# A change to a kernel

A Trainium2 kernel in raw Bass. Each change is traced through the code before it is run; then its result is given, and at the end why.

## The inputs

From the reference program:

~~~python
D_MODEL = 1024
BATCH = 1
SEQ = 512
DEPTH = 1
D_MIX = 2 * D_MODEL
D_CONV = D_MIX // 2
D_LRU = D_MIX - D_CONV
CONV_GROUPS = 8
LRU_HEADS = 8
LRU_HEAD_DIM = D_LRU // LRU_HEADS
CONV_KERNEL = 31
SHORT_CONV = 4
LRU_C = 8.0
D_IN = 3 * D_CONV + 2 * D_LRU
EPS = 1e-6
N_META = 16
GRID_W = 64
Q_BLOCK = 128
ROPE_THETA = 10000.0
MLA_HEADS = 4
Q_LORA = 256
KV_LORA = 128
NOPE_DIM = 128
ROPE_DIM = 64
V_DIM = 128
QK_DIM = NOPE_DIM + ROPE_DIM
GQA_HEADS = 4
GQA_KV_HEADS = 2
GQA_DIM = 128
AXIAL_HALF = GQA_DIM // 2
MLA_WIDTH = MLA_HEADS * V_DIM
GQA_WIDTH = GQA_HEADS * GQA_DIM
MIX_WIDTH = MLA_WIDTH + GQA_WIDTH
IN_SPLITS = (Q_LORA, KV_LORA, ROPE_DIM, GQA_HEADS * GQA_DIM, GQA_KV_HEADS * GQA_DIM, GQA_KV_HEADS * GQA_DIM)
IN_COLS = sum(IN_SPLITS)
IN_OFFSETS = tuple(int(o) for o in np.cumsum(IN_SPLITS)[:-1])
N_EXPERTS = 32
TOP_K = 4
D_FF = D_MODEL
SWIGLU_LIMIT = 7.0
SWIGLU_ALPHA = 1.702
RMS_EPS = 1e-6
LN_EPS = 1e-5
DEEPNORM_ALPHA = (2.0 * DEPTH) ** 0.25
def setup_inputs(seed=0):
    out = dict(first_inputs(seed))
    for name, value in second_inputs(seed + 1).items():
        if name != "x":
            out[name + "_2"] = value
    return out
def setup_inputs(seed=0):
    import zlib
    import numpy as np
    out = dict(_drawn_inputs(seed))
    spreads = {}
    factors = {'dw_b': 4.444,
     'cln_b': 6.888,
     'pw2_b': 3.803,
     'br': 8.0,
     'bi': 4.67,
     'g_q_a_2': 4.67,
     'g_q_gqa_2': 5.606,
     'g_k_gqa_2': 5.089,
     'b_router_2': 3.538,
     'b_gate_up_2': 8.0,
     'b_down_2': 6.41,
     'ln2_b_2': 2.853}
    for name, (base, spread) in spreads.items():
        noise = np.random.default_rng([zlib.crc32(name.encode()), seed]).standard_normal(out[name].shape)
        drawn = base * np.exp(spread * noise) if base else spread * noise
        out[name] = __import__('jax').numpy.asarray(drawn.astype(out[name].dtype))
    for name, factor in factors.items():
        out[name] = (out[name] * factor).astype(out[name].dtype)
    return out
~~~

## The kernel

This version passes the check below. Parts that the changes do not touch are left out, as marked.

~~~python
from contextlib import ExitStack
import math
import concourse.bass as bass
from concourse import mybir
F32 = mybir.dt.float32
F32R = mybir.dt.float32r
I32 = mybir.dt.int32
U32 = mybir.dt.uint32
ALU = mybir.AluOpType
ACT = mybir.ActivationFunctionType
AX = mybir.AxisListType
P = 128
D = 1024
KD = D // P
T = 512
TC = T // P
META = 16
# ... lines 18 to 24 left out
E = 32
TOPK = 4
HM = 4
NOPE, ROPE = 128, 64
LIMIT = 7.0
# ... lines 30 to 35 stand in the diff
                  ("br", 8), ("bi", 8), ("lam", 8), ("dw_b", 8), ("sc_w", 8 * STAPS), ("dw_w", 8 * TAPS),
                  ("g_q_a", 2), ("g_kv_a", 1), ("g_o", 8)):
# ... lines 38 to 42 left out
for _name, _n in (("ident", P), ("ones", P), ("mean", P), ("before", P), ("iota", P), ("over_e", 96), ("over_t", 96),
                  ("dst", 16), ("part1", 1), ("tok", TC), ("eps6", 1), ("eps5", 1), ("hln2", 1), ("tiny", 1), ("one", 1)):
# ... lines 45 to 47 left out
ROWS = {"gate_b": 0, "final_g": 1024, "ln_emb_g": 2048, "ln_emb_b": 3072, "ln1_g": 4096, "ln1_b": 5120, "g_qk": 6144,
        "b_router": 6400, "ln2_g": 6432, "ln2_b": 7456}
NROWS = 8480
RING1 = 3
TILE = 2048
# ... lines 53 to 67 left out
SLOTS = 6
# ... lines 69 to 75 left out
ADDED = [sum(max(x - 1, 0) for x in FIRST_TAPS[:j]) for j in range(9)]
class Steps:
    def __init__(self, eng, sem):
        self.eng, self.sem, self.n = eng, sem, 0
    def go(self, ins):
        self.n += 1
        ins.then_inc(self.sem, 1)
    def wait(self):
        self.eng.wait_ge(self.sem, self.n)
    def link(self, ins):
# ... lines 86 to 91 stand in the diff
            if name not in sems:
                sems[name] = ctx.enter_context(nc.semaphore(name))
            return sems[name]
        def sb(name, shape, dt=F32):
            return ctx.enter_context(nc.sbuf_tensor(name, shape, dt))
        ps = ctx.enter_context(nc.psum_tensor("ps", [P, 8, 512], F32))
        ring = sb("ring", [P, RING1, TILE])
        chan = sb("chan", [P, NCHAN])
        const = sb("const", [P, NCONST])
        qk_rows = sb("qk_rows", [P, 2 * P + E])
        small = sb("small", [P, 512])
        split = sb("split", [P, 2, SPLITS, D], F32R)
        xTs = sb("xTs", [P, 2, KD, P], F32R)
        aTs = sb("aTs", [P, 2, KD, P], F32R)
        ARENA = 29760
        R_FROM, R_TO = 2048, 27552
# ... lines 108 to 114 stand in the diff
        def ch(name, k=0, n=1):
            o = CHAN[name][0] + k
            return chan[:, o:o + n]
        def cst(name, lo=0, hi=None, p=P):
            o, n = CONST[name]
            return const[0:p, o + lo:o + (n if hi is None else hi)]
        class Area:
            def __init__(self, at=0):
                self.at = at
            def take(self, *shape, of=None):
                n = math.prod(shape)
                assert self.at + n <= ARENA, (self.at, n)
                v = arena[:, self.at:self.at + n] if of is None else of[:, self.at - R_FROM:self.at - R_FROM + n]
                self.at += n
                if len(shape) == 2:
                    v = v.rearrange("p (a b) -> p a b", b=shape[1])
                if len(shape) == 3:
                    v = v.rearrange("p (a b c) -> p a b c", b=shape[1], c=shape[2])
                return v
        m1 = Area()
        hT = m1.take(KD, T)
        v = m1.take(KD, T + TAPS - 1)
        vc = m1.take(KD, T)
        ylru = m1.take(KD, T)
        sgt = m1.take(2, T)
        lxb = m1.take(2, T + STAPS - 1)
        xs = m1.take(2, T)
        lsil = m1.take(2, T)
        lru = m1.take(4, T)
        gates_w = m1.take(2 * KD, P)
        hT_rest = m1.take(4, T, of=arena_r)
# ... lines 146 to 151 stand in the diff
            return [x[:, k, :] for k in range(x.shape[1])]
        AT_V, AT_VC = KD * T, KD * T + KD * (T + TAPS - 1)
# ... lines 154 to 158 left out
        gate1 = Area(AT_SGT).take(D)
        rows1 = Area(AT_LRU + 4 * T).take(3, D)
# ... lines 161 to 206 left out
        m3 = Area(0)
        xe = m3.take(D)
        ysb = m3.take(D)
# ... lines 210 to 213 left out
        posm = m3.take(TC, E)
        assert m3.at <= AT_H - KD * E
        ext = Area(after_h).take(SLOTS - RING1, TILE)
        m3 = Area(after_h + (SLOTS - RING1) * TILE)
        ln_rows = m3.take(2, D)
        bdown_raw = m3.take(D)
        bdown = m3.take(D, of=arena_r)
        gT = m3.take(T, of=arena_r)
        mk = m3.take(TC * TOPK, E)
        mkt = m3.take(TC * TOPK, E)
        routed = m3.take(TC, E)
        gm4 = m3.take(TC, P)
        gmat = gm4[:, :, 0:E]
        logit = m3.take(TC, E)
        flags = m3.take(E, 3)
        fsum = m3.take(96)
        feq = m3.take(96)
        ftmp = m3.take(96)
        evb = m3.take(2, P)
        elist = m3.take(ITEMS)
# ... lines 234 to 239 stand in the diff
        ybuf = [ext[:, q // 2, (q % 2) * D:(q % 2 + 1) * D] for q in range(TC)]
        bgu_raw = m3.take(2 * D)
        cols = {}
        used = [0]
        def col(name, n=None):
            if name not in cols:
                cols[name] = (used[0], n)
                used[0] += n
                assert used[0] <= 512
# ... lines 249 to 260 left out
        nv0, gsum = col("nv0", TC), col("gsum", TC)
        ev, tv = col("ev", 1), col("tv", 1)
# ... lines 263 to 272 stand in the diff
            return P if t < TC else META
        BANK_QN = [4 + j for j in range(HM)]
        ONE = cst("one")
        IDENT = cst("ident")
# ... lines 277 to 308 left out
        AT_A, AT_B, AT_C, AT_QP = 0, LC, LC + TC, 2 * LC + TC
# ... lines 310 to 360 left out
        def wait_alone(eng, sem, value):
            eng.wait_ge(sig("list_ready"), 1)
            eng.wait_ge(sem, value)
            eng.wait_ge(sig("list_ready"), 2)
        block = ctx.enter_context(nc.Block())
        @block.sync
        def _(sp):
# ... lines 368 to 371 left out
            def load(n, dst, src):
                if n >= RING1:
                    sp.wait_ge(*last_use(n - RING1))
                sp.dma_start(dst, src).then_inc(tile_ready[n % RING1], 16)
# ... lines 376 to 417 left out
            sp.wait_ge(sig("list_ready"), 3)
            n_items = sp.value_load(nint[0:1, 0:1], min_val=E, max_val=E + 16)
            with sp.Fori(1, n_items) as i:
                e = sp.value_load(eint[0:1, bass.ds(i, 1)], min_val=0, max_val=E - 1)
                for j in range(EXPERT_TILES):
                    before = (i - 1) if j < SLOTS else i
                    wait_alone(sp, sig("lo_ready"), sp.to_reg(before * PAIRS + (LEAD + (j - SLOTS) % EXPERT_TILES + 1)))
                    expert_tile(j, e)
            wait_alone(sp, sig("scattered"), n_items * 16 + 16)
            for t in range(TC):
                sp.dma_start(ybuf[t], y_dram[t * P:(t + 1) * P, :]).then_inc(sig(f"y{t}_in"), 16)
# ... lines 429 to 436 left out
        def _(pool):
# ... lines 438 to 455 left out
            for k in range(KD):
                G.tensor_scalar(crep[:, k, :], cst("ones"), c_act[:, k:k + 1], None, ALU.mult).then_inc(sig("crep"), 1)
# ... lines 458 to 463 stand in the diff
                    pool.wait_ge(sig("tap_made"), MADE[j] + q + 1)
# ... lines 465 to 470 stand in the diff
            pool.wait_ge(sig("pw2_ready"), 2 * N_PW2)
            pool.dma_start(rows1.rearrange("p a b -> p (a b)"),
                           a["rows"][:, ROWS["final_g"]:ROWS["final_g"] + 3 * D].partition_broadcast(P)).then_inc(sig("rows1_in"), 16)
            pool.dma_start(h[0:META, TC, :], a["meta_tokens_2"][:, :]).then_inc(sig("meta_in"), 16)
            def load_rows(dst, name, n, signal):
                pool.dma_start(dst, a["rows"][:, ROWS[name]:ROWS[name] + n].partition_broadcast(P)).then_inc(signal, 16)
            pool.wait_ge(sig("h_ready"), LC)
            pool.dma_start(tab[:, 0:TC, :], a["tab"][0:T, :].rearrange("(t p) n -> p t n", p=P)).then_inc(sig("tab_in"), 16)
            pool.dma_start(tab[0:META, TC, :], a["tab"][T:L, :]).then_inc(sig("tab_in"), 16)
# ... lines 480 to 487 stand in the diff
            pool.wait_ge(sig("pads_zero"), 3)
# ... lines 489 to 492 left out
            nc.gpsimd.memset(gm4[:, :, 3 * E:], 0.0).then_inc(sig("pads_zero"), 1)
            pool.wait_ge(sig("pads_zero"), 5)
            nc.gpsimd.memset(xe, 0.0).then_inc(sig("pads_zero"), 1)
# ... lines 496 to 509 stand in the diff
            for c in range(TC):
                pool.wait_ge(sig("acc"), 2 * (c + 1))
# ... lines 512 to 538 stand in the diff
        @block.tensor
        def _(pe):
# ... lines 541 to 561 left out
            def attention(pe):
                mm = nc.tensor.matmul
                def scores(u):
# ... lines 565 to 569 left out
                    for lo, hi, bb in ((0, T, b), (T, L, b + 1)):
                        dst = ps[:, bb, 0:hi - lo]
# ... lines 572 to 615 left out
            def item_index():
                for c in range(TC):
                    i = mm(ps[:, 4, 0:2], oh[:, c, :], dcur[:, c, :], start=(c == 0), stop=(c == TC - 1))
                i.then_inc(sig("idx_ps"), 1)
# ... lines 620 to 623 left out
            def experts(pe):
                for c in range(TC):
                    pe.wait_ge(sig("masks"), c + 1)
                    for cc in range(c + 1):
                        mm(ps[:, 3, c * E:(c + 1) * E], cst("before") if cc == c else cst("ones"), routed[:, cc, :],
                           start=(cc == 0), stop=(cc == c))
                for c in range(TC):
                    i = mm(ps[:, 3, TC * E:(TC + 1) * E], cst("ones"), routed[:, c, :], start=(c == 0), stop=(c == TC - 1))
                i.then_inc(sig("lists_ps"), 1)
                pe.wait_ge(sig("oh_ready"), 1)
                item_index()
                pe.wait_ge(sig("over_ready"), 2)
                for q in range(2):
                    i = mm(ps[:, 3, q * E:(q + 1) * E], evb[0:E, q, :], cst("ident", 0, E, E), start=True, stop=True)
                i.then_inc(sig("lists_ps"), 1)
                pe.wait_ge(sig("masks"), TC + 2)
                for c in range(TC):
                    i = nc.tensor.transpose(ps[:, 5, c * P:(c + 1) * P], gm4[:, c, :], IDENT)
# ... lines 642 to 648 stand in the diff
                    for q in range(2):
                        mm(ps[:, BIAS_BANK[2 * (c % 2) + q], :], gT[:, c * P:(c + 1) * P], bdown[:, q * 512:(q + 1) * 512],
                           start=True, stop=True).then_inc(sig("bdown_ps"), 1)
                pe.wait_ge(sig("gathered"), 16)
                nc.tensor.transpose(ps[:, 7, 0:P], xe[:, 0:P], IDENT).then_inc(sig("hi_used"), SPLITS)
                nc.tensor.transpose(ps[:, 7, 0:P], xe[:, 0:P], IDENT).then_inc(sig("lo_used"), SPLITS // 2)
                turn(xe[:, 0:512], 7).then_inc(sig("xt_ps"), 1)
                turn(xe[:, 512:1024], 1).then_inc(sig("xt_ps"), 1)
                pe.wait_ge(sig("acc"), 2 * TC)
                pe.wait_ge(sig("list_ready"), 3)
                n_items = pe.value_load(nint[0:1, 0:1], min_val=E, max_val=E + 16)
                with pe.Fori(0, n_items) as i:
# ... lines 661 to 665 left out
                    def pair(p, banks, lhs, k, start, stop):
# ... lines 667 to 675 left out
                    for half in range(2):
                        pe.wait_ge(sig("lin_ready"), i * 2 + (half + 1))
                        for p in range(4):
                            if p == 1:
                                if half == 0:
                                    pe.wait_ge(sig("eo_ready"), i + 1)
                                for q in range(2):
                                    mm(ps[:, 2 * half + q, :], eo[:], bgu[:, half * D + q * 512:half * D + (q + 1) * 512], start=False, stop=False)
                            if half == 1 and p == 2:
# ... lines 685 to 696 stand in the diff
                        if p == 1:
                            pe.wait_ge(sig("act_ready"), i * 2 + 2)
                            turn(actv[:, 512:1024], 6).then_inc(sig("at_ps"), 1)
                            pe.wait_ge(sig("gathered"), i * 16 + 32)
                            turn(xe[:, 0:512], 7).then_inc(sig("xt_ps"), 1)
                            turn(xe[:, 512:1024], 1).then_inc(sig("xt_ps"), 1)
                        if p == 2:
                            pe.wait_ge(sig("at_lo"), i * 2 + 4)
                        pair(8 + p, 4, aTs, 2 * p, p == 0, p == 3)
            pe.wait_ge(sig("const_in"), 16)
            for kk in range(KD):
                pe.wait_ge(sig("xsq"), kk + 1)
                mm(ps[:, 4, :], cst("mean"), rep[:, kk % 2, :], start=(kk == 0), stop=(kk == KD - 1)).then_inc(sig("xsq_summed"), 1)
# ... lines 710 to 729 left out
            for n in range(N_IN):
                if n >= 2:
                    pe.wait_ge(sig("u_taken"), n - 1)
                dst = [ps[:, 2 * (n % 2) + half, :] for half in range(2)]
# ... lines 734 to 804 left out
            def turn_h(i):
# ... lines 806 to 814 left out
                for k in range(KD):
                    dst = ps[:, b, k * META:(k + 1) * META] if t == TC else ps[:, b + k // 4, (k % 4) * P:(k % 4 + 1) * P]
# ... lines 817 to 990 left out
        def _(act):
# ... lines 992 to 1007 left out
            def lru_act(j):
# ... lines 1009 to 1021 left out
                st.wait()
# ... lines 1023 to 1026 left out
                A(r, r, ACT.Exp, scale=0.5, bias=cst("hln2")).then_inc(sig("mult"), 1)
# ... lines 1028 to 1057 left out
            for n in range(18):
# ... lines 1059 to 1063 left out
                if n < KD:
                    for q in range(FIRST_TAPS[n]):
# ... lines 1066 to 1069 left out
                        else:
                            at = ADDED[n] + q - 1
                            if at >= 4:
                                act.wait_ge(sig("tap_added"), at - 3)
                            A(tap_out[:, at % 4, :], src, ACT.Copy, scale=w).then_inc(sig("tap_made"), 1)
# ... lines 1075 to 1246 left out
            def mix_high(i):
# ... lines 1248 to 1253 left out
                dst = split[:, 0, 2 * (n % 2):2 * (n % 2) + 2, :].rearrange("p a b -> p (a b)")
# ... lines 1255 to 1306 left out
            for t in range(TC):
                act.wait_ge(sig("best"), t + 1)
                A(gates[:, t, :], v8[:, t, 0:TOPK], ACT.Exp, bias=nv0[:, t:t + 1], accum_out=gsum[:, t:t + 1]).then_inc(sig("gate_exp"), 1)
            act.wait_ge(sig("lists_ps"), 3)
            A(gT, ps[:, 5, :], ACT.Copy).then_inc(sig("gT"), 1)
            def high(x, q, bank, signal):
                A(x[:, 0, 4 * q:4 * q + 4, :], ps[:, bank, :].rearrange("p (k n) -> p k n", k=4), ACT.Copy).then_inc(signal, 1)
            for q in range(2):
                act.wait_ge(sig("xt_ps"), q + 1)
                high(xTs, q, 7 - 6 * q, sig("xt_hi"))
            act.wait_ge(sig("list_ready"), 3)
            act.wait_ge(sig("gate_exp"), TC)
            A(unused, ONE, ACT.Sigmoid)
# ... lines 1320 to 1326 stand in the diff
                    for c in range(lo, hi):
                        if c % 2 == 0:
# ... lines 1329 to 1352 left out
                for q in range(2):
                    act.wait_ge(sig("xt_ps"), i * 2 + 3 + q)
# ... lines 1355 to 1366 left out
        def _(dve):
# ... lines 1368 to 1398 left out
            def one_tap(j, bank):
# ... lines 1400 to 1405 left out
                dst = ps[:, 4 + j % 4, :] if in_bank[j] else vc[:, j, :]
# ... lines 1407 to 1431 left out
            def weights_low(s):
# ... lines 1433 to 1436 left out
                V.tensor_tensor(lo[:, c_], tile(ring_tile(s))[:, c_], hi[:, c_], ALU.subtract).then_inc(sig("w_lo"), 1)
            def lru_vec(j):
                r, ig, s, al = (lru[:, q, :] for q in range(4))
                dve.wait_ge(sig("logs"), j + 1)
                V.tensor_tensor(r, r, s, ALU.subtract).then_inc(sig("logd"), 1)
# ... lines 1442 to 1451 left out
            for k in range(KD):
                dve.wait_ge(sig("hT_hi"), k + 1)
# ... lines 1454 to 1459 stand in the diff
                    dve.wait_ge(sig("u_ready"), 2 * n + 2)
                    dve.wait_ge(sig("u_sig"), n + 1)
# ... lines 1462 to 1466 left out
                elif n < 16:
# ... lines 1468 to 1473 left out
                    at = 0
                    for q in range(1, STAPS):
                        if q >= 2:
                            conv_taps(1)
                            dve.wait_ge(sig("dve_step"), at)
                        i = V.scalar_tensor_tensor(x_, lxb[:, j % 2, q:q + T], ch("sc_w", j * STAPS + q), x_, ALU.mult, ALU.add)
                        if q < STAPS - 1:
                            st.go(i)
                            at = st.n
# ... lines 1483 to 1488 left out
                else:
# ... lines 1490 to 1496 left out
                    if n == 19:
                        dve.wait_ge(sig("mod_cols"), 2)
                        for k in range(KD):
                            V.tensor_tensor(vc[:, k, :], vc[:, k, :], ps[:, 4, :], ALU.subtract).then_inc(sig("v_pass"), 1)
# ... lines 1501 to 1508 left out
                        for k in range(KD):
                            dve.wait_ge(sig("v_act"), 2 * KD + k + 1)
                            V.tensor_tensor(vc_lo[k], vc[:, k, :], vc_hi[k], ALU.subtract).then_inc(sig("v_pass"), 1)
# ... lines 1512 to 1516 left out
                    st.wait()
            weights_low(1)
            for k in range(4, KD):
                dve.wait_ge(sig("parts_hi"), k - 3)
                V.tensor_tensor(ylru_lo[k], ylru[:, k, :], ylru_hi[k], ALU.subtract).then_inc(sig("parts"), 1)
# ... lines 1522 to 1526 left out
            for n in range(N_PW2):
# ... lines 1528 to 1530 left out
                for m in (2 * n, 2 * n + 1):
                    dve.wait_ge(sig("parts_hi"), 4 + m + 1)
                    V.tensor_tensor(scs_lo[m], scs[:, m, :], scs_hi[m], ALU.subtract).then_inc(sig("parts"), 1)
                weights_low(n + 2)
            for k in range(4):
                dve.wait_ge(sig("parts_hi"), 4 + KD + k + 1)
                V.tensor_tensor(ylru_lo[k], ylru[:, k, :], ylru_hi[k], ALU.subtract).then_inc(sig("parts"), 1)
# ... lines 1538 to 1552 left out
            def norm_stats(t):
# ... lines 1554 to 1563 left out
                st.wait()
# ... lines 1565 to 1578 left out
            def h_low(i):
                t = ORDER[i]
                for q in range(2):
                    dve.wait_ge(sig("hT2"), max(2 * i + q + 1, 2))
                    V.tensor_tensor(hz[t][:, 1, 4 * q:4 * q + 4, :], turned_h(i, q), hz[t][:, 0, 4 * q:4 * q + 4, :], ALU.subtract).then_inc(sig("hT_lo"), 1)
# ... lines 1584 to 1603 left out
            def z_sums(unit):
                g, t = Z_UNITS[unit]
                r = rows_of(t)
                z, n_, at = ((zA, 3, 0), (zB, 4, 3), (zC, 2, 7))[g]
# ... lines 1608 to 1621 left out
            def rotate(dst1, dst2, x1, x2_, cos, sin, t1, t2, signal=None):
# ... lines 1623 to 1630 left out
                else:
                    i.then_inc(signal, 1)
# ... lines 1633 to 1646 left out
            def rotate_heads(unit):
                g, t = Z_UNITS[unit]
                r = rows_of(t)
                z, n_, at, col0, first, two = ((zB, 4, 0, 0, AT_B, 2), (zC, 2, 4, P, AT_C, 4))[g - 1]
# ... lines 1651 to 1655 left out
                st.wait()
# ... lines 1657 to 1721 left out
            def mix_low(i):
# ... lines 1723 to 1728 left out
                V.scalar_tensor_tensor(split[:, 1, s_, :].rearrange("p a b -> p (a b)")[:, c_], tile(T_O + n)[:, c_], ch("g_o", 4 * (n // 2) + kk),
                                       split[:, 0, s_, :].rearrange("p a b -> p (a b)")[:, c_], ALU.mult, ALU.subtract).then_inc(sig("w_lo"), 1)
# ... lines 1731 to 1736 left out
            def oT_low(t):
                for q in range(2):
                    dve.wait_ge(sig("oT"), 2 * t + q + 1)
                    V.tensor_tensor(oT[t][:, 1, 4 * q:4 * q + 4, :], ps[:, TURN_BANK[t] + q, :].rearrange("p (k n) -> p k n", k=4),
                                    oT[t][:, 0, 4 * q:4 * q + 4, :], ALU.subtract).then_inc(sig("oT_lo"), 1)
# ... lines 1742 to 1759 left out
            V.tensor_tensor(bgu[E:2 * E, :], bgu_raw[E:2 * E, :], bgu[E:2 * E, :], ALU.subtract).then_inc(sig("bgu_lo"), 1)
            V.tensor_tensor(bdown[2 * E:3 * E, :], bdown_raw[2 * E:3 * E, :], bdown[2 * E:3 * E, :], ALU.subtract).then_inc(sig("bgu_lo"), 1)
            for i in range(12, 16):
                mix_low(i)
            def h1_norm(t):
                dve.wait_ge(sig("o_used"), t + 3)
                for half in range(2):
                    c_ = slice(half * 512, (half + 1) * 512)
                    st.go(V.scalar_tensor_tensor(h1[:, t, c_], h[:, t, c_], ALPHA, ps[:, OUT_BANK[t] + half, :], ALU.mult, ALU.add))
                st.wait()
                for q in range(2):
                    st.go(V.bn_stats(bn_part[:, t, 6 * q:6 * q + 6], h1[:, t, q * 512:(q + 1) * 512]))
# ... lines 1772 to 1778 stand in the diff
                V.scalar_tensor_tensor(h1[:, t, :], h1[:, t, :], ln_rstd[:, t:t + 1], ln_rows[:, 1, :], ALU.mult, ALU.add).then_inc(sig("h1_ready"), 1)
            def spread(x, n):
                return x.rearrange("p (m o) -> p m o", o=1).to_broadcast([P, x.shape[1], n])
            def over_k(x, n):
                return x.rearrange("p (t k) e -> p t e k", t=n)
            def choose(t):
                k_ = slice(TOPK * t, TOPK * (t + 1))
# ... lines 1786 to 1790 left out
                st.link(V.tensor_copy(if4[:, k_], i8[:, t, 0:TOPK]))
                st.link(V.tensor_tensor(mk[:, k_, :], cst("iota", 0, E).rearrange("p (o e) -> p o e", o=1).to_broadcast([P, TOPK, E]),
                                        spread(if4[:, k_], E), ALU.is_equal))
                V.tensor_reduce(routed[:, t:t + 1, :], over_k(mk[:, k_, :], 1), AX.X, ALU.add).then_inc(sig("masks"), 1)
# ... lines 1795 to 1800 left out
            st.link(V.tensor_tensor(gates, gates, spread(gsum, TOPK), ALU.mult))
            st.link(V.tensor_tensor(mkt, mk, spread(gates.rearrange("p t k -> p (t k)"), E), ALU.mult))
            V.tensor_reduce(gmat, over_k(mkt, TC), AX.X, ALU.add).then_inc(sig("masks"), 1)
            dve.wait_ge(sig("lists_ps"), 1)
            dve.wait_ge(sig("masks"), TC + 1)
            st.go(V.tensor_scalar(dcur[:, :, 0], cst("tok"), -NONE, None, ALU.add))
            st.link(V.scalar_tensor_tensor(posm.rearrange("p t e -> p (t e)"), ps[:, 3, 0:TC * E], 1.0, routed.rearrange("p t e -> p (t e)"), ALU.add, ALU.mult))
            st.link(V.tensor_scalar(posm, posm, -1.0, None, ALU.add))
            def slots_of(m, s):
                s.go(V.tensor_copy(cur.rearrange("p (t o) -> p t o", o=1), posm[:, :, m:m + 1]))
                s.link(V.tensor_copy(dcur[:, :, 1:2], gm4[:, :, m:m + 1]))
# ... lines 1812 to 1821 stand in the diff
            slots_of(0, st)
            one_hot()
            st.go(V.memset(top, LIMIT))
            st.go(V.memset(sig_top, SWALPHA * LIMIT))
            for t in range(3):
# ... lines 1827 to 1834 stand in the diff
            st.link(V.tensor_tensor(ftmp, feq, cst("over_e"), ALU.mult))
            st.link(V.tensor_reduce(ev, ftmp, AX.X, ALU.add))
            st.link(V.tensor_tensor(ftmp, feq, cst("over_t"), ALU.mult))
            st.link(V.tensor_reduce(tv, ftmp, AX.X, ALU.add))
            st.link(V.tensor_scalar(tv, tv, NONE, None, ALU.add))
            for q, x in enumerate((ev, tv)):
                V.tensor_scalar(evb[:, q, :], cst("ones"), x, None, ALU.mult).then_inc(sig("over_ready"), 1)
            V.tensor_copy(gm4[:, :, E:3 * E].rearrange("p t (o e) -> p t o e", o=2),
                          gmat.rearrange("p t (o e) -> p t o e", o=1).to_broadcast([P, TC, 2, E])).then_inc(sig("masks"), 1)
            st.go(V.tensor_copy(elist[:, 0:E], cst("iota", 0, E)))
            st.go(V.memset(tlist[:, 0:E], 0.0))
            dve.wait_ge(sig("lists_ps"), 2)
            st.go(V.tensor_copy(elist[:, E:2 * E], ps[:, 3, 0:E]))
            V.tensor_copy(tlist[:, E:2 * E], ps[:, 3, E:2 * E]).then_inc(sig("list_ready"), 1)
# ... lines 1849 to 1854 stand in the diff
            for c in range(TC):
                for q in range(2):
                    dve.wait_ge(sig("bdown_ps"), 2 * c + q + 1)
                    x = h1[:, c, q * 512:(q + 1) * 512]
# ... lines 1859 to 1871 stand in the diff
                low(xTs, q, 7 - 6 * q, sig("xt_lo"))
            dve.wait_ge(sig("lin_ready"), 2)
            dve.wait_ge(sig("at_lo"), 2)
            n_items = dve.value_load(nint[0:1, 0:1], min_val=E, max_val=E + 16)
            with dve.Fori(0, n_items) as i:
                def split_low(p):
# ... lines 1878 to 1880 left out
                    V.tensor_tensor(split[:, 1, s_, :].rearrange("p a b -> p (a b)"), chunk_pair(p),
                                    split[:, 0, s_, :].rearrange("p a b -> p (a b)"), ALU.subtract).then_inc(sig("lo_ready"), 1)
# ... lines 1883 to 1890 left out
                def activation(half):
                    a_ = actv[:, half * 512:(half + 1) * 512]
                    dve.wait_ge(sig("lin_ready"), i * 2 + (half + 3))
# ... lines 1894 to 1916 stand in the diff
                split_low(8)
                clip_linear(1)
# ... lines 1919 to 1923 left out
                split_low(10)
                for q in range(2):
# ... lines 1926 to 1932 stand in the diff
                    st.go(V.bn_stats(bn_part[:, t, 6 * q:6 * q + 6], ybuf[t][:, q * 512:(q + 1) * 512]))
                st.wait()
# ... lines 1935 to 1939 left out
            def last_gain(t):
                dve.wait_ge(sig("ln2_normed"), t + 1)
                st.link(V.tensor_tensor(ybuf[t], ybuf[t], ln_rows[:, 0, :], ALU.mult))
            last_stats(0)
            for t in range(TC):
# ... lines 1945 to 1948 left out
                if t < TC - 1:
                    V.tensor_tensor(ybuf[t], ybuf[t], ln_rows[:, 1, :], ALU.add).then_inc(sig("out_ready"), 1)
            for q in range(2):
                x = ybuf[TC - 1][:, q * 512:(q + 1) * 512]
                V.tensor_tensor(x, x, ln_rows[:, 1, q * 512:(q + 1) * 512], ALU.add).then_inc(sig("out_ready"), 1)
# ... lines 1954 to 1989 left out
def kernel(**inputs):
# ... lines 1991 to 2021 left out
    h1_dram = nc.dram_tensor("h1_rows", (T, D), F32, kind="Internal").ap()
    y_dram = nc.dram_tensor("y_rows", (TOPK * T, D), F32, kind="Internal").ap()
# ... lines 2024 to 2027 left out
~~~

## The check

Each version is built for the chip and then run in the instruction-level simulator with its race detector on. The run must end, and the outputs must be finite and agree with the reference within bounds. A version can fail by a data race, a semaphore race, a deadlock, NaN or inf, wrong values, a read of memory that it has not written, or a refusal by the build. The simulator fills memory that was never written with NaN and refuses most reads of bytes that still belong to an earlier tile.

## Change 1, to the kernel above

~~~diff
--- before.py
+++ after.py
@@ -30,6 +30,7 @@
 SWALPHA = 1.702
 NONE = 4096.0
 ITEMS = 64
+BLOCKS = E * 4
 CHAN = {}
 _at = 0
 for _name, _n in (("c", 8), ("norm_g", 8), ("mod_b", 16), ("cln_g", 8), ("cln_b", 8), ("pw2_b", 8), ("sc_b", 8),
@@ -86,6 +87,8 @@
         self.go(ins)
         self.wait()
 def program(nc, a, out, h1_dram, y_dram):
+    slot_rows = nc.dram_tensor("slot_rows", (P * BLOCKS, 2), F32, kind="Internal").ap()
+    slot_blocks = slot_rows.rearrange("(p b) w -> p b w", b=BLOCKS)
     with ExitStack() as ctx:
         sems = {}
         def sig(name):
@@ -108,7 +111,14 @@
         with nc.sbuf_tensor("arena_head", [P, R_FROM], F32):
             with nc.sbuf_tensor("arena_r", [P, R_TO - R_FROM], F32R) as arena_r:
                 pass
+        FILL_AT = ARENA - 842
+        with nc.sbuf_tensor("fill_head", [P, FILL_AT], F32):
+            with nc.sbuf_tensor("fill_i", [P, 2 * BLOCKS], I32) as fill_i:
+                pass
         arena = sb("arena", [P, ARENA])
+        with nc.sbuf_tensor("slots_i", [P, 36], I32) as slots_i:
+            pass
+        slots = sb("slots", [P, 36])
         bgu = sb("bgu", [P, 2 * D], F32R)
         eo = sb("eo", [P, P], F32R)
         hTm = sb("hTm", [P, 2, KD, META], F32R)
@@ -146,6 +156,8 @@
         mod_acc = lru.rearrange("p a b -> p (a b)")
         rep = m1.take(2, T)
         crep = m1.take(KD, P)
+        assert m1.at <= FILL_AT
+        fill = arena[:, FILL_AT:FILL_AT + 2 * BLOCKS].rearrange("p (b w) -> p b w", w=2)
         scs = Area(KD * T).take(KD, T)
         tap_out = ylru[:, 4:KD, :]
         def halves(x):
@@ -234,6 +246,8 @@
         tlist = m3.take(ITEMS)
         v8 = m3.take(TC, 8)
         if4 = m3.take(TC * TOPK)
+        place, over = m3.take(TC * TOPK), m3.take(TC * TOPK)
+        blist = m3.take(ITEMS)
         gates = m3.take(TC, TOPK)
         cur = m3.take(TC)
         dcur = m3.take(TC, 2)
@@ -263,10 +277,12 @@
         spare, ln_shift = col("spare", 1), col("ln_shift", TC)
         top, sig_top, mark = col("top", 1), col("sig_top", 1), col("mark", 2)
         i8 = sb("i8", [P, TC, 8], U32)
-        idx_g = sb("idx_g", [P, 1], I32)
-        pair = sb("pair", [P, 2])
-        gate_s = sb("gate_s", [P, 1])
-        idx_s = sb("idx_s", [P, 1], I32)
+        slot_g, slot_s = slots[:, 0:2], slots[:, 2:4]
+        idx_g, idx_s, gate_s = slots_i[:, 0:1], slots_i[:, 2:3], slots[:, 3:4]
+        pair_rows = slots[:, 4:36].rearrange("p (j w) -> p j w", w=2)
+        pair_rows_i = slots_i[:, 4:36].rearrange("p (j w) -> p j w", w=2)
+        row_at = sb("row_at", [P, TC * TOPK], I32)
+        bint = sb("bint", [1, ITEMS], I32)
         eint = sb("eint", [1, ITEMS], I32)
         nint = sb("nint", [1, 1], I32)
         def rows_of(t):
@@ -458,6 +474,8 @@
             pool.wait_ge(sig("mod_used"), N_MOD)
             pool.dma_start(gates_w[:, 0:KD, :], a["wr"].rearrange("h d e -> d h e")).then_inc(sig("gates_in"), 16)
             pool.dma_start(gates_w[:, KD:, :], a["wi"].rearrange("h d e -> d h e")).then_inc(sig("gates_in"), 16)
+            pool.wait_ge(sig("slots_made"), 2)
+            pool.dma_start(slot_blocks, fill).then_inc(sig("slots_stored"), 16)
             for j in range(KD):
                 for q in range(1, FIRST_TAPS[j]):
                     at = ADDED[j] + q - 1
@@ -465,6 +483,7 @@
                     if at > 0:
                         pool.wait_ge(sig("tap_added"), at)
                     G.tensor_tensor(vc[:, j, :], vc[:, j, :], tap_out[:, at % 4, :], ALU.add).then_inc(sig("tap_added"), 1)
+            pool.wait_ge(sig("slots_stored"), 16)
             pool.wait_ge(sig("u_taken"), N_IN)
             pool.dma_start(gate1[:], a["rows"][:, ROWS["gate_b"]:ROWS["gate_b"] + D].partition_broadcast(P)).then_inc(sig("gateb_in"), 16)
             pool.dma_start(x2[:], a["x"].rearrange("(t p) d -> p t d", p=P)).then_inc(sig("xtok_in"), 16)
@@ -480,8 +499,8 @@
             load_rows(qk_rows[:], "g_qk", 2 * P + E, sig("rows2_in"))
             pool.wait_ge(sig("o_taken"), 8 * TC)
             pool.dma_start(wrouter, a["w_router_2"].rearrange("(k p) e -> p k e", p=P)).then_inc(sig("router_in"), 16)
-            load_rows(ln_rows[:, 0, :], "ln1_g", D, sig("ln1_rows_in"))
-            load_rows(ln_rows[:, 1, :], "ln1_b", D, sig("ln1_rows_in"))
+            load_rows(ln_rows[:, 0, :], "ln1_g", D, sig("ln_rows_in"))
+            load_rows(ln_rows[:, 1, :], "ln1_b", D, sig("ln_rows_in"))
             for q in range(2):
                 pool.dma_start(bgu_raw[q * E:(q + 1) * E, :], a["b_gate_up_2"][:, :]).then_inc(sig("bgu_in"), 16)
             nc.gpsimd.memset(bgu_raw[2 * E:, :], 0.0).then_inc(sig("pads_zero"), 1)
@@ -496,14 +515,15 @@
             for t in range(TC):
                 pool.wait_ge(sig("h1_ready"), t + 1)
                 pool.dma_start(h1_dram[t * P:(t + 1) * P, :], h1[:, t, :]).then_inc(sig("h1_stored"), 16)
-            load_rows(ln_rows[:, 0, :], "ln2_g", D, sig("rows3_in"))
-            load_rows(ln_rows[:, 1, :], "ln2_b", D, sig("rows3_in"))
+            load_rows(ln_rows[:, 0, :], "ln2_g", D, sig("ln_rows_in"))
+            load_rows(ln_rows[:, 1, :], "ln2_b", D, sig("ln_rows_in"))
             pool.wait_ge(sig("pads_zero"), 6)
             pool.wait_ge(sig("h1_stored"), 16 * TC)
             last_token = pool.to_reg(T - 1)
             last_row = pool.to_reg(T + P - 1)
+            last_slot = pool.to_reg(P * BLOCKS - 1)
             def gather():
-                nc.gpsimd.indirect_dma_start(out=xe, out_offset=None, in_=h1_dram, in_offset=bass.IndirectOffsetOnAxis(idx_g[:, 0:1], 0),
+                nc.gpsimd.indirect_dma_start(out=xe, out_offset=None, in_=h1_dram, in_offset=bass.IndirectOffsetOnAxis(idx_g, 0),
                                              bounds_check=last_token, oob_is_err=False).then_inc(sig("gathered"), 16)
             pool.wait_ge(sig("idx0_ready"), 1)
             gather()
@@ -512,27 +532,35 @@
                 pool.dma_start(y_dram[c * P:(c + 1) * P, :], h1[:, c, :]).then_inc(sig("y_begun"), 16)
                 if c == 0:
                     pool.dma_start(y_dram[T:T + P, :], h1[:, 0, :]).then_inc(sig("y_begun"), 16)
+            pool.wait_ge(sig("slots_made"), 4)
+            for j in range(TC * TOPK):
+                nc.gpsimd.indirect_dma_start(out=slot_rows, out_offset=bass.IndirectOffsetOnAxis(row_at[:, j:j + 1], 0), in_=pair_rows[:, j, :],
+                                             in_offset=None, bounds_check=last_slot, oob_is_err=True).then_inc(sig("slots_stored"), 16)
             pool.wait_ge(sig("list_ready"), 3)
             n_items = pool.value_load(nint[0:1, 0:1], min_val=E, max_val=E + 16)
             def scatter():
-                nc.gpsimd.indirect_dma_start(out=y_dram, out_offset=bass.IndirectOffsetOnAxis(idx_s[:, 0:1], 0), in_=ysb, in_offset=None,
+                nc.gpsimd.indirect_dma_start(out=y_dram, out_offset=bass.IndirectOffsetOnAxis(idx_s, 0), in_=ysb, in_offset=None,
                                              bounds_check=last_row, oob_is_err=True, compute_op=ALU.add).then_inc(sig("scattered"), 16)
             outputs = pool.to_reg(n_items + 1)
             pool.wait_ge(sig("y_begun"), 16 * (TC + 1))
+            pool.wait_ge(sig("slots_stored"), 16 * (TC * TOPK + 1))
             with pool.Fori(1, n_items + 1) as m:
                 i = m - 1
+                def load_slots(dst, item, signal):
+                    b = pool.value_load(bint[0:1, bass.ds(item, 1)], min_val=0, max_val=BLOCKS - 1)
+                    pool.dma_start(dst.rearrange("p (o w) -> p o w", o=1), slot_blocks[:, bass.ds(b, 1), :]).then_inc(signal, 16)
+                wait_alone(pool, sig("gathered"), pool.to_reg(m * 16))
+                load_slots(slot_g, m, sig("slot_g_in"))
                 wait_alone(pool, sig("y_ready"), m)
                 scatter()
-                wait_alone(pool, sig("idx_ready"), m)
+                wait_alone(pool, sig("xt_ps"), pool.to_reg(m * 2))
+                wait_alone(pool, sig("slot_g_in"), pool.to_reg(m * 16))
                 gather()
+                wait_alone(pool, sig("scattered"), pool.to_reg(m * 16))
+                load_slots(slot_s, i, sig("slot_s_in"))
                 wait_alone(pool, sig("hi_used"), pool.to_reg(i * CHUNKS + (SPLITS + 11)))
                 e = pool.value_load(eint[0:1, bass.ds(m, 1)], min_val=0, max_val=E - 1)
                 both_rows(nc.gpsimd.tensor_tensor, e)
-                e = pool.value_load(eint[0:1, bass.ds(m + 1, 1)], min_val=0, max_val=E - 1)
-                nc.gpsimd.tensor_copy(dcur[:, :, 1:2], gm4[:, :, bass.ds(e, 1)])
-                nc.gpsimd.tensor_tensor(cur.rearrange("p (t o) -> p t o", o=1), posm[:, :, bass.ds(e, 1)],
-                                        tlist[:, bass.ds(m + 1, 1)].rearrange("p (t o) -> p t o", o=1).to_broadcast([P, TC, 1]),
-                                        ALU.subtract).then_inc(sig("cur_ready"), 1)
             wait_alone(pool, sig("y_ready"), outputs)
             scatter()
             wait_alone(pool, sig("gathered"), n_items * 16 + 16)
@@ -642,7 +670,7 @@
                 i.then_inc(sig("lists_ps"), 1)
                 pe.wait_ge(sig("gT"), 2)
                 pe.wait_ge(sig("bgu_lo"), 2)
-                pe.wait_ge(sig("pair_ready"), 1)
+                pe.wait_ge(sig("idx0_ready"), 1)
                 for c in range(TC):
                     if c >= 2:
                         pe.wait_ge(sig("acc"), 2 * (c - 1))
@@ -685,12 +713,7 @@
                                 pe.wait_ge(sig("act_ready"), i * 2 + 1)
                                 turn(actv[:, 0:512], 6).then_inc(sig("at_ps"), 1)
                             pair(4 * half + p, 2 * half, xTs, 2 * p, p == 0, p == 3)
-                        if half == 0:
-                            pe.wait_ge(sig("oh_ready"), i + 2)
-                            pe.wait_ge(sig("y_ready"), i + 1)
-                            item_index()
-                    pe.wait_ge(sig("idx_ready"), i + 1)
-                    pe.wait_ge(sig("pair_ready"), i + 2)
+                    pe.wait_ge(sig("y_ready"), i + 1)
                     for p in range(4):
                         if p == 0:
                             pe.wait_ge(sig("at_lo"), i * 2 + 3)
@@ -1320,7 +1343,7 @@
             n_items = act.value_load(nint[0:1, 0:1], min_val=E, max_val=E + 16)
             def output(n):
                 act.wait_ge(sig("lo_used"), n * PAIRS + SPLITS // 2)
-                act.wait_ge(sig("idxs_ready"), n * 2 + 2)
+                act.wait_ge(sig("slot_s_in"), n * 16 + 16)
                 A(ysb, ps[:, 4:6, :].rearrange("p a b -> p (a b)"), ACT.Copy, scale=gate_s[:]).then_inc(sig("y_ready"), 1)
             with act.Fori(0, n_items) as i:
                 def split_high(lo, hi):
@@ -1454,6 +1477,9 @@
                 V.tensor_tensor(hT_low[k], hT[:, k, :], hT_hi[k], ALU.subtract).then_inc(sig("hT_low"), 1)
             weights_low(-N_INR)
             weights_low(-N_INR + 1)
+            V.tensor_scalar(fill_i.rearrange("p (b w) -> p b w", w=2)[:, :, 0], cst("tok", TC - 1, TC).to_broadcast([P, BLOCKS]), float(P), None,
+                            ALU.add).then_inc(sig("slots_made"), 1)
+            V.memset(fill[:, :, 1], 0.0).then_inc(sig("slots_made"), 1)
             for n in range(N_IN):
                 b = 2 * (n % 2)
                 if n < 16:
@@ -1772,7 +1798,7 @@
                 st.wait()
                 V.bn_aggr(bn_mv[:, t, :], bn_part[:, t, :]).then_inc(sig("ln1_var"), 1)
                 if t == 0:
-                    dve.wait_ge(sig("ln1_rows_in"), 32)
+                    dve.wait_ge(sig("ln_rows_in"), 32)
                 dve.wait_ge(sig("ln1_var"), t + 1)
                 st.link(V.scalar_tensor_tensor(h1[:, t, :], h1[:, t, :], bn_mv[:, t, 0:1], ln_rows[:, 0, :], ALU.subtract, ALU.mult))
                 dve.wait_ge(sig("ln1_rstd"), t + 1)
@@ -1812,10 +1838,6 @@
             def one_hot():
                 V.tensor_tensor(oh, cst("iota").rearrange("p (o e) -> p o e", o=1).to_broadcast([P, TC, P]), spread(cur, P),
                                 ALU.is_equal).then_inc(sig("oh_ready"), 1)
-            def row_numbers(signal):
-                V.tensor_scalar(idx_g[:], ps[:, 4, 0:1], NONE, None, ALU.add).then_inc(signal, 1)
-            def rows_and_gates():
-                V.tensor_copy(pair[:], ps[:, 4, 0:2]).then_inc(sig("pair_ready"), 1)
             def low(x, q, bank, signal):
                 V.tensor_tensor(x[:, 1, 4 * q:4 * q + 4, :], ps[:, bank, :].rearrange("p (k n) -> p k n", k=4),
                                 x[:, 0, 4 * q:4 * q + 4, :], ALU.subtract).then_inc(signal, 1)
@@ -1827,8 +1849,7 @@
                 st.go(V.tensor_scalar(flags[:, :, t], ps[:, 3, TC * E:(TC + 1) * E], float(P * (t + 1)), None, ALU.is_gt))
             st.wait()
             dve.wait_ge(sig("idx_ps"), 1)
-            row_numbers(sig("idx0_ready"))
-            rows_and_gates()
+            V.tensor_scalar(idx_g, ps[:, 4, 0:1], NONE, None, ALU.add).then_inc(sig("idx0_ready"), 1)
             fl = flags.rearrange("p e t -> p (e t)")
             st.link(V.tensor_tensor_scan(fsum, cst("ones", 0, 96), fl, 0.0, ALU.mult, ALU.add))
             st.link(V.scalar_tensor_tensor(feq, fsum, cst("part1"), fl, ALU.is_equal, ALU.mult))
@@ -1849,6 +1870,21 @@
             st.wait()
             V.tensor_copy(eint[0:1, :], elist[0:1, :]).then_inc(sig("list_ready"), 1)
             V.tensor_scalar(nint[0:1, :], fsum[0:1, 95:96], float(E), None, ALU.add).then_inc(sig("list_ready"), 1)
+            st.link(V.tensor_scalar(blist, tlist, 1.0 / P, None, ALU.mult))
+            st.link(V.scalar_tensor_tensor(blist, elist, 4.0, blist, ALU.mult, ALU.add))
+            V.tensor_copy(bint[0:1, :], blist[0:1, :]).then_inc(sig("list_ready"), 1)
+            by_k = lambda x: x.rearrange("p (t k) e -> p t k e", t=TC)
+            st.link(V.tensor_tensor(by_k(mkt), by_k(mk), posm.rearrange("p t (o e) -> p t o e", o=1).to_broadcast([P, TC, TOPK, E]), ALU.mult))
+            st.link(V.tensor_reduce(place, mkt, AX.X, ALU.add))
+            st.link(V.tensor_scalar(over, place, float(P), None, ALU.is_ge))
+            for x in (2 * P, 3 * P):
+                st.link(V.scalar_tensor_tensor(over, place, float(x), over, ALU.is_ge, ALU.add))
+            st.link(V.scalar_tensor_tensor(place, if4, 4.0 / BLOCKS, place, ALU.mult, ALU.add))
+            st.link(V.tensor_scalar(place, place, float(BLOCKS), None, ALU.mult))
+            V.scalar_tensor_tensor(row_at[:], over, float(1 - P * BLOCKS), place, ALU.mult, ALU.add).then_inc(sig("slots_made"), 1)
+            st.go(V.tensor_copy(pair_rows_i[:, :, 0].rearrange("p (t k) -> p t k", t=TC), spread(cst("tok"), TOPK)))
+            st.wait()
+            V.tensor_copy(pair_rows[:, :, 1], gates.rearrange("p t k -> p (t k)")).then_inc(sig("slots_made"), 1)
             dve.wait_ge(sig("gT"), 1)
             V.tensor_tensor(gT[E:2 * E, :], ps[E:2 * E, 5, :], gT[E:2 * E, :], ALU.subtract).then_inc(sig("gT"), 1)
             dve.wait_ge(sig("h1_stored"), 16 * TC)
@@ -1859,13 +1895,11 @@
                     V.scalar_tensor_tensor(x, x, ALPHA, ps[:, BIAS_BANK[2 * (c % 2) + q], :], ALU.mult, ALU.add).then_inc(sig("acc"), 1)
             dve.wait_ge(sig("list_ready"), 3)
             st.link(V.tensor_scalar(spare, cst("tok", TC - 1, TC), float(P), None, ALU.add))
-            V.tensor_copy(idx_s[:], spare).then_inc(sig("idxs_ready"), 1)
-            V.memset(gate_s[:], 0.0).then_inc(sig("idxs_ready"), 1)
+            st.link(V.memset(gate_s, 0.0))
+            V.tensor_copy(idx_s, spare).then_inc(sig("slot_s_in"), 16)
             V.memset(glu[:, 0, 0:1], 0.0).then_inc(sig("lin_ready"), 2)
             V.memset(glu[:, 1, 0:1], 0.0).then_inc(sig("at_lo"), 2)
             both_rows(V.tensor_tensor, 0)
-            slots_of(1, st)
-            V.memset(mark[:, 0:1], 0.0).then_inc(sig("cur_ready"), 1)
             V.memset(mark[:, 1:2], 0.0).then_inc(sig("lo_ready"), LEAD)
             for q in range(2):
                 dve.wait_ge(sig("xt_hi"), q + 1)
@@ -1894,23 +1928,12 @@
                     V.scalar_tensor_tensor(a_, a_, 1.0, gsig[:, half, :], ALU.add, ALU.mult).then_inc(sig("act_ready"), 1)
                 for p in range(4):
                     split_low(p)
-                dve.wait_ge(sig("cur_ready"), i + 1)
-                one_hot()
                 split_low(4)
-                dve.wait_ge(sig("idx_ps"), i + 2)
-                dve.wait_ge(sig("gathered"), i * 16 + 16)
-                row_numbers(sig("idx_ready"))
                 split_low(5)
                 clip_linear(0)
                 gate_part(0)
                 activation(0)
                 split_low(6)
-                dve.wait_ge(sig("scattered"), i * 16 + 16)
-                dve.wait_ge(sig("pair_ready"), i + 1)
-                V.tensor_copy(gate_s[:], pair[:, 1:2]).then_inc(sig("idxs_ready"), 1)
-                V.tensor_scalar(idx_s[:], pair[:, 0:1], NONE, spare, ALU.add, ALU.min).then_inc(sig("idxs_ready"), 1)
-                dve.wait_ge(sig("idxs_ready"), i * 2 + 4)
-                rows_and_gates()
                 split_low(7)
                 dve.wait_ge(sig("at_hi"), i * 2 + 1)
                 low(aTs, 0, 6, sig("at_lo"))
@@ -1926,7 +1949,7 @@
                     dve.wait_ge(sig("xt_hi"), i * 2 + 3 + q)
                     low(xTs, q, 7 - 6 * q, sig("xt_lo"))
                 split_low(11)
-            dve.wait_ge(sig("rows3_in"), 32)
+            dve.wait_ge(sig("ln_rows_in"), 64)
             def last_stats(t):
                 dve.wait_ge(sig(f"y{t}_in"), 16)
                 for q in range(2):
~~~

### Trace

1. The diff, hunk by hunk.
- `BLOCKS = E * 4` = 128.
- DRAM `slot_rows` [16384, 2] and its view `slot_blocks` [128, 128, 2].
- `fill_i` I32 alias at `FILL_AT`; `slots`/`slots_i` alias, 36 columns.
- `fill` view in the arena; new `place`, `over`, `blist`, `row_at`, `bint`; `idx_g`, `idx_s`, `gate_s` become views of `slots`.
- Pool stores `fill` under `slots_made` 2 and `slots_stored` 16.
- `ln1_rows_in` and `rows3_in` become `ln_rows_in`.
- Pool scatters 16 column pairs under `slots_made` 4, and its loop uses `slot_g_in` and `slot_s_in`; `cur_ready` goes.
- PE: `idx0_ready` replaces `pair_ready`; the loop's `item_index` goes, and `y_ready` stays.
- ACT: `slot_s_in` replaces `idxs_ready`.
- DVE: fills, `blist`/`bint`, `row_at`, `pair_rows`; the loop's index work is removed.

2. `ln_rows_in`. Can the ln2 loads meet the wait of 32? They are issued after `pool.wait_ge(sig("h1_ready"), t + 1)` for t=3. DVE's wait of 32 stands before the first `h1_ready`, so only the ln1 loads can supply it. The end wait of 64 counts four DMAs of 16. This closes.

3. Fill address. m1 sums to 4096+4336+4096+4096+1024+1030+1024+1024+2048+2048+2048+1024+1024 = 28918, exactly ARENA−842, so the assert holds. `fill` spans columns 28918 to 29174. `fill_i` is placed by a head of 28918*4 = 115672 bytes, which is not a multiple of 32. If raw allocation rounded starts up, the alias would shift; no printed line says it does, so this stays an unknown and is not used as a finding. Both fill writes count in `slots_made` (2), and Pool waits for 2. Its next bulk loads stand after `slots_stored` 16.

4. Row arithmetic. `over` = number of thresholds 128, 256, 384 reached. `place` = (pos + 4e/128)*128 = 128·pos + 4e. Adding over*(1−16384) gives 128·(pos−128·over) + 4e + over. For pos=130, e=5: 16640+20−16383 = 277 = 2*128+21, which is partition 2, block 4*5+1. The value is at most 127*128+127 = 16383, within `last_slot`. All intermediates stay far below 2^24 in fp32.

The fill token is 384+p+128 = 512+p. It is past `last_token`, so the gather drops it; for the scatter it lies in the spare rows, with gate 0.

5. Item prefetch. At m = n_items, `bint[m]` lies in the 64 entries (n_items ≤ 48). All 64 are initialised by the two E-wide halves of `elist` and `tlist`. A used overflow item's exact tile value depends on `over_t`, which is not printed.

6. Pool loop against gather. m=1: `gathered` 16 means gather 0 has finished reading `idx_g`; then `slot_g` is loaded. `xt_ps` ≥ 2 means PE has read `xe`; with `slot_g_in` 16, gather 1 follows. PE trip i=0 waits for `gathered` 32, which that gather supplies. m=2 needs `xt_ps` 4, from the turns of i=0. At m=n_items the same holds, and the tail waits for n_items*16+16. There is no cycle.

7. Scatter side. DVE gives `slot_s_in` 16 for the dummy slot. `output(0)` raises `y_ready` to 1, scatter 1 makes `scattered` 16, then the load for item 0 makes `slot_s_in` 32, which `output(1)` awaits. Trip n needs 16n+16, and the last (n_items) gets 16+16·n_items. This also protects `ysb`, `idx_s` and `gate_s` from being overwritten during a scatter. The waits removed with `idxs_ready` are thus replaced. One DMA per slot semaphore is in flight, so partial counts cannot satisfy a full wait.

8. Bank 4. The only `item_index` left is the first one; DVE's read of bank 4 raises `idx0_ready`, and PE waits for it before the bias matmuls. In the loop, `pe.wait_ge(sig("y_ready"), i + 1)` stands before pairs into banks 4 and 5. Closed by that wait.

9. `bint`. It raises `list_ready` to 4, while Pool waits for 3. Can Pool load it early? Pool has already passed `slots_made` 4, whose increment belongs to a later DVE instruction, after several `st.link` completions. VectorE's queue is strict FIFO in the Trainium skill's PSUM page, so the order is indirect, through queue order rather than a count of `bint` itself. Not the strongest suspicion.

10. Now the input of `blist`. The writer is `V.tensor_copy(tlist[:, E:2 * E], ps[:, 3, E:2 * E]).then_inc(sig("list_ready"), 1)`. It is not an `st.go`, so `st.n` does not count it. The next `st.wait()` covers the `elist` copies and the memset of `tlist[:, 0:E]` only. Then come the `eint` copy (`list_ready`), the `nint` tensor_scalar (`list_ready`), and `st.link(V.tensor_scalar(blist, tlist, 1.0 / P, None, ALU.mult))`.

Does any wait on `list_ready` stand between? None does; DVE's own `dve.wait_ge(sig("list_ready"), 3)` comes after the bias accumulation. The link waits after its instruction, not before it. Previously only Pool read `tlist` in the printed lines, after `list_ready` 3, so the passing code needed no DVE wait here.

11. Does queue order close it? The Trainium skill's Vector engine page says DRAIN does not make a same-engine read-after-write safe, and that a semaphore is what is needed; it also reports that one intervening op removed the stale read in its measurements. Two ops intervene, so silicon would probably read the right bytes. A race detector, however, looks for an ordering edge. The kernel's own habit points that way: DVE waits on its own `masks` TC+1 and `ln1_var` before reading what it wrote. The `tlist` pair has no such edge.

12. The other new DVE chains: `blist` to `bint`, `mkt` to `place`, `over`, `row_at` are linked. `mkt` is rewritten after the `masks` TC+1 wait. `pair_rows` has `st.wait()` between its two columns; `row_at` and the second column count in `slots_made`. `gates` and `if4` were linked earlier.

The 16 indirect stores into `slot_rows` are in flight together; their rows are distinct by step 4, and Pool waits for 16*17 before the loop. A detector taking the whole tensor for a scatter would also object there, but that is not known.

13. Weighing: the values, counts and loop handshakes agree. The unprotected VectorE write and read of `tlist[:, E:2E]` holds on every schedule and is met before the expert loop. The forecast is a data race, with doubt because two instructions separate the pair and a detector might accept that.

Verdict before the run: it fails with a data race (chance of passing: 30 in 100).

### Result

The version read memory that it had not written, or went out of bounds.

~~~text
RuntimeError: Attempt to read data for sbuf tensor arena (id: 18) accessed memory that's potentially conflicting with
  - fill_i (line 116, 
~~~

## Trying a fix

The message, cut after `line 116,`, says that a read of `arena` met bytes belonging to `fill_i`; id 18 is the arena's number. DVE writes column 0 of the fill through `fill_i` and column 1 through `fill`, a view of `arena`; Pool then stores all of `fill` to `slot_blocks`. The change set this off by writing bytes under one tensor and reading them under another. `slots` and `slots_i` repeat the slip in `pair_rows`, and in `idx_g` and `idx_s` after each load. Each of these bytes is to be read through the tensor that last wrote it: keep tokens as exact fp32 values in the table and convert a loaded token into an integer tile before its DMA. Step 10's unordered `tlist` read would stand next, so it gets a wait; step 9's uncounted `bint` gets a direct one too.

~~~diff
--- before.py
+++ after.py
@@ -113,10 +113,5 @@
                 pass
         FILL_AT = ARENA - 842
-        with nc.sbuf_tensor("fill_head", [P, FILL_AT], F32):
-            with nc.sbuf_tensor("fill_i", [P, 2 * BLOCKS], I32) as fill_i:
-                pass
         arena = sb("arena", [P, ARENA])
-        with nc.sbuf_tensor("slots_i", [P, 36], I32) as slots_i:
-            pass
         slots = sb("slots", [P, 36])
         bgu = sb("bgu", [P, 2 * D], F32R)
@@ -279,11 +274,11 @@
         i8 = sb("i8", [P, TC, 8], U32)
         slot_g, slot_s = slots[:, 0:2], slots[:, 2:4]
-        idx_g, idx_s, gate_s = slots_i[:, 0:1], slots_i[:, 2:3], slots[:, 3:4]
+        gate_s = slots[:, 3:4]
         pair_rows = slots[:, 4:36].rearrange("p (j w) -> p j w", w=2)
-        pair_rows_i = slots_i[:, 4:36].rearrange("p (j w) -> p j w", w=2)
         row_at = sb("row_at", [P, TC * TOPK], I32)
         bint = sb("bint", [1, ITEMS], I32)
         eint = sb("eint", [1, ITEMS], I32)
-        nint = sb("nint", [1, 1], I32)
+        ints = sb("ints", [P, 3], I32)
+        nint, idx_g, idx_s = ints[0:1, 0:1], ints[:, 1:2], ints[:, 2:3]
         def rows_of(t):
             return P if t < TC else META
@@ -537,7 +532,9 @@
                 nc.gpsimd.indirect_dma_start(out=slot_rows, out_offset=bass.IndirectOffsetOnAxis(row_at[:, j:j + 1], 0), in_=pair_rows[:, j, :],
                                              in_offset=None, bounds_check=last_slot, oob_is_err=True).then_inc(sig("slots_stored"), 16)
-            pool.wait_ge(sig("list_ready"), 3)
+            pool.wait_ge(sig("list_ready"), 4)
             n_items = pool.value_load(nint[0:1, 0:1], min_val=E, max_val=E + 16)
-            def scatter():
+            def scatter(made):
+                nc.gpsimd.tensor_copy(idx_s, slot_s[:, 0:1]).then_inc(sig("slots_made"), 1)
+                wait_alone(pool, sig("slots_made"), made)
                 nc.gpsimd.indirect_dma_start(out=y_dram, out_offset=bass.IndirectOffsetOnAxis(idx_s, 0), in_=ysb, in_offset=None,
                                              bounds_check=last_row, oob_is_err=True, compute_op=ALU.add).then_inc(sig("scattered"), 16)
@@ -553,7 +550,9 @@
                 load_slots(slot_g, m, sig("slot_g_in"))
                 wait_alone(pool, sig("y_ready"), m)
-                scatter()
+                scatter(pool.to_reg(m * 2 + 3))
                 wait_alone(pool, sig("xt_ps"), pool.to_reg(m * 2))
                 wait_alone(pool, sig("slot_g_in"), pool.to_reg(m * 16))
+                nc.gpsimd.tensor_copy(idx_g, slot_g[:, 0:1]).then_inc(sig("slots_made"), 1)
+                wait_alone(pool, sig("slots_made"), pool.to_reg(m * 2 + 4))
                 gather()
                 wait_alone(pool, sig("scattered"), pool.to_reg(m * 16))
@@ -563,5 +562,5 @@
                 both_rows(nc.gpsimd.tensor_tensor, e)
             wait_alone(pool, sig("y_ready"), outputs)
-            scatter()
+            scatter(n_items * 2 + 5)
             wait_alone(pool, sig("gathered"), n_items * 16 + 16)
         @block.tensor
@@ -1478,5 +1477,5 @@
             weights_low(-N_INR)
             weights_low(-N_INR + 1)
-            V.tensor_scalar(fill_i.rearrange("p (b w) -> p b w", w=2)[:, :, 0], cst("tok", TC - 1, TC).to_broadcast([P, BLOCKS]), float(P), None,
+            V.tensor_scalar(fill[:, :, 0], cst("tok", TC - 1, TC).to_broadcast([P, BLOCKS]), float(P), None,
                             ALU.add).then_inc(sig("slots_made"), 1)
             V.memset(fill[:, :, 1], 0.0).then_inc(sig("slots_made"), 1)
@@ -1871,4 +1870,5 @@
             V.tensor_copy(eint[0:1, :], elist[0:1, :]).then_inc(sig("list_ready"), 1)
             V.tensor_scalar(nint[0:1, :], fsum[0:1, 95:96], float(E), None, ALU.add).then_inc(sig("list_ready"), 1)
+            dve.wait_ge(sig("list_ready"), 3)
             st.link(V.tensor_scalar(blist, tlist, 1.0 / P, None, ALU.mult))
             st.link(V.scalar_tensor_tensor(blist, elist, 4.0, blist, ALU.mult, ALU.add))
@@ -1883,5 +1883,5 @@
             st.link(V.tensor_scalar(place, place, float(BLOCKS), None, ALU.mult))
             V.scalar_tensor_tensor(row_at[:], over, float(1 - P * BLOCKS), place, ALU.mult, ALU.add).then_inc(sig("slots_made"), 1)
-            st.go(V.tensor_copy(pair_rows_i[:, :, 0].rearrange("p (t k) -> p t k", t=TC), spread(cst("tok"), TOPK)))
+            st.go(V.tensor_copy(pair_rows[:, :, 0].rearrange("p (t k) -> p t k", t=TC), spread(cst("tok"), TOPK)))
             st.wait()
             V.tensor_copy(pair_rows[:, :, 1], gates.rearrange("p t k -> p (t k)")).then_inc(sig("slots_made"), 1)
@@ -1897,5 +1897,5 @@
             st.link(V.tensor_scalar(spare, cst("tok", TC - 1, TC), float(P), None, ALU.add))
             st.link(V.memset(gate_s, 0.0))
-            V.tensor_copy(idx_s, spare).then_inc(sig("slot_s_in"), 16)
+            V.tensor_copy(slot_s[:, 0:1], spare).then_inc(sig("slot_s_in"), 16)
             V.memset(glu[:, 0, 0:1], 0.0).then_inc(sig("lin_ready"), 2)
             V.memset(glu[:, 1, 0:1], 0.0).then_inc(sig("at_lo"), 2)
~~~

Both integer aliases are gone, and tokens up to 639 are exact in fp32. Pool's conversions take `slots_made` on from 4: trip m waits for 2m+3 and 2m+4, the last scatter for 2·n_items+5, so no semaphore is added. An index is overwritten only after its DMA ended. The list waits order `tlist` and `bint`. Space grows by two words. The remaining risk is the sixteen concurrent scatters, if the detector takes all of `slot_rows`. Chance of passing: 64 in 100.

The patched version stopped with an error in the simulator.

~~~text
RuntimeError: Attempt to update semaphore #158 slot_s_in in software dma but it must start at 0 and instead its value is 16
~~~

### A second try, on top of the first

The first fault is gone: the run went past the fill store, the scatters into `slot_rows` and the first scatter into `y_dram`, and another fault that it hid now shows. The message says that a software DMA updates `slot_s_in`, semaphore 158, which must start at 0 but holds 16. The 16 is DVE's `.then_inc(sig("slot_s_in"), 16)` for the dummy slot; the DMA is Pool's first `load_slots(slot_s, ...)`. Change 1 set both on one semaphore, and the Trainium skill's DMA page asks for a semaphore at 0 at first DMA use. The dummy's signal has to go elsewhere: a fifth `list_ready`, which ACT awaits before its loop, needs no new semaphore. `output` then waits for n*16, which counts only loads. DVE first waits for `list_ready` 4, so the fifth increment follows those that Pool counts.

~~~diff
--- before.py
+++ after.py
@@ -1337,5 +1337,5 @@
                 act.wait_ge(sig("xt_ps"), q + 1)
                 high(xTs, q, 7 - 6 * q, sig("xt_hi"))
-            act.wait_ge(sig("list_ready"), 3)
+            act.wait_ge(sig("list_ready"), 5)
             act.wait_ge(sig("gate_exp"), TC)
             A(unused, ONE, ACT.Sigmoid)
@@ -1343,5 +1343,5 @@
             def output(n):
                 act.wait_ge(sig("lo_used"), n * PAIRS + SPLITS // 2)
-                act.wait_ge(sig("slot_s_in"), n * 16 + 16)
+                act.wait_ge(sig("slot_s_in"), n * 16)
                 A(ysb, ps[:, 4:6, :].rearrange("p a b -> p (a b)"), ACT.Copy, scale=gate_s[:]).then_inc(sig("y_ready"), 1)
             with act.Fori(0, n_items) as i:
@@ -1894,8 +1894,8 @@
                     x = h1[:, c, q * 512:(q + 1) * 512]
                     V.scalar_tensor_tensor(x, x, ALPHA, ps[:, BIAS_BANK[2 * (c % 2) + q], :], ALU.mult, ALU.add).then_inc(sig("acc"), 1)
-            dve.wait_ge(sig("list_ready"), 3)
+            dve.wait_ge(sig("list_ready"), 4)
             st.link(V.tensor_scalar(spare, cst("tok", TC - 1, TC), float(P), None, ALU.add))
             st.link(V.memset(gate_s, 0.0))
-            V.tensor_copy(slot_s[:, 0:1], spare).then_inc(sig("slot_s_in"), 16)
+            V.tensor_copy(slot_s[:, 0:1], spare).then_inc(sig("list_ready"), 1)
             V.memset(glu[:, 0, 0:1], 0.0).then_inc(sig("lin_ready"), 2)
             V.memset(glu[:, 1, 0:1], 0.0).then_inc(sig("at_lo"), 2)
~~~

Now only loads raise `slot_s_in`: output n waits for 16n, and load n follows `scattered`, hence `y_ready` n+1, so no uncounted increment races. ACT's wait for five cannot close a cycle in the printed lines, since `gT` and both `xt_hi` halves precede it and DVE needs nothing later from ACT to reach the copy. No semaphore or space is added. What remains is a fault later in the expert loop that the stop hid, most likely an ordering one. Chance of passing: 72 in 100.

The patched version passed the check.

The run confirms the patch as a whole, not on a chip. It cures both faults. No run left out the list waits alone, so "would stand next" stays untested. The contents of `tok` stand in left-out lines; the 639 is inferred from `last_row`, which is `T + P - 1`. The table gives up integer tokens, and each trip gains two Pool copies with waits. The copy into `idx_g` could also stand before the `xt_ps` wait if the `slot_g_in` wait moved with it, since `gathered` frees `idx_g` and `slot_g_in` shows that `slot_g` is filled.

## Why change 1 failed

The deciding rule is the stated check: most reads of bytes that still belong to an earlier tile are refused, and the store's read of `fill` is one. Before the change `idx_g` and `idx_s` were tensors of their own, written and read under one name.

The second rule is that a semaphore stands at 0 at its first software DMA use; `idxs_ready` was raised by DVE alone.

If both allocations coincide, the chip would hold the intended bits; the printed code does not settle that.

The trace in hindsight. Step 3 went wrong. It asked only whether the addresses matched and whether the semaphores ordered the accesses, and never under which tensor name the even words are written and then read. The sums in that step (28918, 115672) are right.

Step 1 is wrong to call `idx_g` and `idx_s` views of `slots`: they are views of `slots_i`, and only `gate_s` is a view of `slots`. Steps 6, 7 and 12 missed the same split in `slots`.

Step 7 also counted the dummy's 16 and the loads' increments on `slot_s_in` correctly, but did not ask whether a DMA may start on a semaphore that DVE has already raised.

The existing `arena_r` alias is no licence: its printed later use, such as `bdown`, reads and writes through the same view.

Step 13 ranked the `tlist` hazard first, though the `fill` DMA comes much earlier. That missing wait is a separate weakness that no run shows; the patched version adds `dve.wait_ge(sig("list_ready"), 3)` before the read.

To carry over. When a raw Bass change overlays a second tensor on the same SBUF bytes to get another dtype, check for each word that its last write and its read go through the same tensor; matching addresses and semaphores do not satisfy the simulator's ownership check. When a software DMA takes over a semaphore, check that nothing has raised it before the first DMA.
